# A change to a kernel

A Trainium2 kernel in raw Bass. Each change is traced through the code before it is run; then its result is given, and at the end why.

## The inputs

From the reference program:

~~~python
D_MODEL = 1024
BATCH = 1
SEQ = 512
DEPTH = 2
DEC_BATCH = 8
DEC_SEQ = 1
PAST_LEN = 512
PAGE_SIZE = 128
M_HEADS = 4
M_HEAD_DIM = 128
G_HEADS = 4
G_KEY_DIM = 64
G_VAL_DIM = 128
G_GATE_RANK = 16
G_GATE_TAU = 16.0
A_HEADS = 8
A_QK_DIM = 64
A_V_DIM = 128
CHUNK = 64
Q_BLOCK = 128
FFN_HIDDEN = 2816
CONV_WIDTH = 3
NORM_EPS = 1e-6
N_REC_LAYERS = (DEPTH + 1) // 2
N_ATT_LAYERS = DEPTH // 2
M_W = M_HEADS * M_HEAD_DIM
GK_W = G_HEADS * G_KEY_DIM
GV_W = G_HEADS * G_VAL_DIM
REC_IN_SIZES = (M_W, M_W, M_W, M_W, M_HEADS, M_HEADS, GK_W, GK_W, GV_W, GV_W, G_GATE_RANK)
REC_IN_W = sum(REC_IN_SIZES)
REC_OUT_W = M_W + GV_W
A_QK_W = A_HEADS * 2 * A_QK_DIM
A_V_W = A_HEADS * A_V_DIM
ATT_IN_W = 2 * A_QK_W + A_V_W
kernel_name = 'hybrid_mlstm_gla_diffattn_convffn_step'
~~~

The reference program's inputs, by name, type and shape:

~~~text
x_prompt: float32 [1, 512, 1024]
x_sample: float32 [8, 1, 1024]
state_mlstm_C: float32 [1, 8, 4, 128, 128]
state_mlstm_n: float32 [1, 8, 4, 128]
state_mlstm_m: float32 [1, 8, 4]
state_gla_S: float32 [1, 8, 4, 64, 128]
state_ffn_conv: float32 [2, 8, 2, 2816]
cache_k: float32 [1, 40, 128, 8, 128]
cache_v: float32 [1, 40, 128, 8, 128]
page_table: int32 [8, 4]
norm_mix_g: float32 [2, 1024]
norm_ffn_g: float32 [2, 1024]
rec_w_in: float32 [1, 1024, 3608]
rec_b_mgate: float32 [1, 8]
rec_w_gate_up: float32 [1, 16, 256]
rec_b_gate: float32 [1, 256]
rec_m_norm_g: float32 [1, 128]
rec_g_norm_g: float32 [1, 128]
rec_w_out: float32 [1, 1024, 1024]
att_w_in: float32 [1, 1024, 3072]
att_q_norm_g: float32 [1, 64]
att_k_norm_g: float32 [1, 64]
att_lambda_q1: float32 [1, 64]
att_lambda_k1: float32 [1, 64]
att_lambda_q2: float32 [1, 64]
att_lambda_k2: float32 [1, 64]
att_out_norm_g: float32 [1, 128]
att_w_out: float32 [1, 1024, 1024]
ffn_w_up: float32 [2, 1024, 2816]
ffn_w_gate: float32 [2, 1024, 2816]
ffn_conv_w: float32 [2, 3, 2816]
ffn_conv_b: float32 [2, 2816]
ffn_w_down: float32 [2, 2816, 1024]
~~~

## The kernel

This version passes the check below. Parts that the changes do not touch are left out, as marked.

~~~python
import math
from contextlib import ExitStack
import concourse.bass as bass
import numpy as np
from concourse import mybir
P = 128
D_MODEL, T, B = 1024, 512, 8
NT = T + B
HALF = NT // 2
KT = D_MODEL // P
M_HEADS, G_PAIRS, A_HEADS, A_QK = 4, 2, 8, 64
G_KEY = 64
FFN = 2816
FT = FFN // P
KD = FT // 2
PAGE, PAGES, POOL = 128, 4, 40
# ... lines 17 to 19 left out
LC_G = 128
NC_G = T // LC_G
BLK = 32
# ... lines 23 to 25 left out
NEG = -1e30
# ... lines 27 to 30 left out
RAW = 4
PHASES = [("rec_in", S_REC_IN, KT), ("rec_out", S_OUT, KT), ("ffn0", S_FFN, KT), ("down0", S_DOWN, KD),
          ("att_q", A_HEADS, KT), ("att_kv", 2 * A_HEADS, KT), ("att_out", S_OUT, KT), ("ffn1", S_FFN, KT), ("down1", S_DOWN, KD)]
FIRST_SLABS = [28, 0, 4, 8, 12]
HEAD_SLABS = [[13, 1, 5, 9, 24, 25], [14, 2, 6, 10, 26, 27], [15, 3, 7, 11, 16, 17], [18, 19, 20, 21, 22, 23]]
REC_TILES = FIRST_SLABS + sum(HEAD_SLABS, [])
PER_HEAD = len(HEAD_SLABS[0])
FIRST = {}
# ... lines 39 to 43 left out
PARAMS = [("g_mix0", KT), ("g_ffn0", KT), ("g_mix1", KT), ("g_ffn1", KT),
# ... lines 45 to 53 left out
    at, out = 0, {}
# ... lines 55 to 58 left out
class Steps:
    def __init__(self, sem, names):
        self.sem, self.names = sem, names.split()
        self.n = len(self.names)
    def at(self, name, r=0):
        return r * self.n + self.names.index(name) + 1
    def all(self, r):
        return r * self.n
def build(nc, a):
    F32, F32R, I32 = mybir.dt.float32, mybir.dt.float32r, mybir.dt.int32
    ALU, ACT, AX = mybir.AluOpType, mybir.ActivationFunctionType, mybir.AxisListType
    V, S, G, TE = nc.vector, nc.scalar, nc.gpsimd, nc.tensor
    ds = bass.ds
    ctx = ExitStack()
    with ctx:
        END = 229344
        def place(name, shape, dt=F32, at=None):
            size = 4 * int(np.prod(shape[1:]))
            size += -size % 32
            assert at[0] + size <= END, (name, at[0] + size)
            t = nc.alloc_sbuf_tensor_at(name, shape, dt, offset=at[0])
            at[0] += size
            return t
        def sem(name):
            return ctx.enter_context(nc.semaphore(name))
# ... lines 84 to 88 left out
        one = place("one", [P, 1], at=hold)
        conv_end = place("conv_end", [P, FT, 2 + B], at=hold)
        raw = place("raw", [P, RAW, KD * P], at=hold)
        w_hi = place("w_hi", [P, 2, KD * P], F32R, at=hold)
        w_lo = place("w_lo", [P, 2, KD * P], F32R, at=hold)
        pages_at = hold[0]
        k_pages = place("k_pages", [P, PAGES, D_MODEL], at=[pages_at])
# ... lines 96 to 100 left out
        at = [norm_at]
# ... lines 102 to 104 left out
        at = [region]
# ... lines 106 to 118 left out
        at = [work]
# ... lines 120 to 126 left out
        at = [work]
# ... lines 128 to 146 left out
        at = [region]
# ... lines 148 to 152 left out
        at = [region + 12 * NT * 4]
# ... lines 154 to 157 left out
        at = [rows_at]
# ... lines 159 to 161 left out
        at = [work]
# ... lines 163 to 171 left out
        at = [region]
# ... lines 173 to 180 left out
        at = [region]
        n_hi = place("n_hi", [P, KT, NT], F32R, at=at)
        n_lo = place("n_lo", [P, KT, NT], F32R, at=at)
        zq = place("zq", [P, A_HEADS, NT], at=at)
        catt = place("catt", [P, columns(CONSTS_ATT)[1]], at=at)
        ptab = place("ptab", [1, B * PAGES], I32, at=at)
        lam = place("lam", [P, 4], at=at)
        coef = place("coef", [P, 2], at=at)
        g_o2 = place("g_o2", [P, 1], at=at)
        qs = place("qs", [P, A_HEADS, B], at=at)
        ks = place("ks", [P, A_HEADS, B], at=at)
        vs = place("vs", [P, A_HEADS, B], at=at)
        qn = place("qn", [P, 2, NT], at=at)
        kn = place("kn", [P, 2, NT], at=at)
# ... lines 195 to 198 left out
        mx = place("mx", [P, 2, 2], at=at)
        sm = place("sm", [P, 2, 2], at=at)
        rs = place("rs", [P, 2, 2], at=at)
        s_sc = place("s_sc", [P, PAGES, 16], at=at)
        s_m = place("s_m", [P, 1], at=at)
        s_dm = place("s_dm", [P, 16], at=at)
        m_all = place("m_all", [P, B, 16], at=at)
        l_all = place("l_all", [P, B, 16], at=at)
        s_sum = place("s_sum", [P, 16], at=at)
        vn = place("vn", [P, NT], at=at)
        at_t = place("at_t", [P, 2, T], at=at)
        sq3 = place("sq3", [P, 3, NT], at=at)
# ... lines 211 to 219 stand in the diff
        o_rows = place("o_rows", [P, P], at=at)
        s_o = place("s_o", [P, 64], at=at)
        s_o2 = place("s_o2", [P, 64], at=at)
        s_r2 = place("s_r2", [P, 2, 64], at=at)
        ps = ctx.enter_context(nc.psum_tensor("ps", [P, 8, 512], F32))
        def p_(name, k=0, n=None):
            lo, hi = columns(PARAMS)[0][name]
            return par[:, lo + k:(hi if n is None else lo + k + n)]
        def c_(name):
            for table, t in ((CONSTS, cst), (CONSTS_REC, crec), (CONSTS_ATT, catt)):
                cols = columns(table)[0]
                if name in cols:
                    return t[:, cols[name][0]:cols[name][1]]
# ... lines 233 to 238 left out
        IDENT, ONES = c_("ident"), c_("ones")
# ... lines 240 to 244 left out
        crec_in, catt_in, ptab_in = sem("crec_in"), sem("catt_in"), sem("ptab_in")
# ... lines 246 to 259 left out
        nP = Steps(sem("norm_pe"), "sum")
        gtD = Steps(sem("gate_dve"), "f i neg lf b m lfm ms ri a nm r20 r21 r22 r23 s0 s1 s2 mo0")
        gtA = Steps(sem("gate_act"), "exp ln acol")
        gtP = Steps(sem("gate_pe"), "acol")
        mP = Steps(sem("mlstm_pe"), "bc0 bc1 bc2 bcs scores vtr ktr num0 st0 num1 st1 num2 st2 num3 st3 dens ssq")
        mA = Steps(sem("mlstm_act"), "ws wi en e kt vt abs abs_s sq lr rms")
        mD = Steps(sem("mlstm_dve"), "em qw ve p cn0 cn1 cn2 cn3 nend den rden h vw kw nw ns nq kv cs cq hs dn rd hs2 t mix")
        hA, hD = Steps(sem("mlstm_out_act"), "hi"), Steps(sem("mlstm_out_dve"), "lo")
# ... lines 268 to 273 left out
        fD = Steps(sem("ffn_dve"), "u t0 t1 s1 t2 s0 scaled prod lo")
        dA = Steps(sem("gla_decay_act"), "one same far near kend qe aend")
        dD = Steps(sem("gla_decay_dve"), "bc far near kend one qk_far qk_near kd qd")
        gP = Steps(sem("gla_pe"), "vt kdt nearA nearB far st vb oi os")
        gA = Steps(sem("gla_act"), "vt kdt far as diag osc")
        gD = Steps(sem("gla_dve"), "n16 n8 n4 n2 n1 n0 s0 s1 s2 s3 kv ss")
        gG = Steps(sem("gla_pool"), "dv sa")
        zG = Steps(sem("gla_zero"), "att")
        oP = Steps(sem("gla_out_pe"), "ssq0 ssq1")
        oA = Steps(sem("gla_out_act"), "sq0 sq1 lr0 rms0 lr1 rms1 hi0 hi1")
        oD = Steps(sem("gla_out_dve"), "tp0 t0 mix0 tp1 t1 mix1 lo0 lo1")
        small = Steps(sem("small"), "one eps")
        pads = Steps(sem("pads"), "pad")
        NEXT = "sqq lrq rq kr sqk vr lrk rk vt ssq ssk vtr qn kn"
# ... lines 288 to 304 stand in the diff
        past_out, past_in = sem("past_out"), sem("past_in")
        eA = Steps(sem("heads_act"), "hi0 hi1 hi2")
        eD = Steps(sem("heads_dve"), "lo0 lo1 lo2")
        block = ctx.enter_context(nc.Block())
        def wait(eng, steps, name, r=0):
            eng.wait_ge(steps.sem, steps.at(name, r))
        def is_a_wait(v):
            return not isinstance(v, int) or v > 0
        @block.sync
        def _(sp):
            def load_slab(name, nk, i, s):
# ... lines 316 to 320 left out
                sp.dma_start(raw[:, slot, 0:nk * P], a["w_" + name][4 * i + s]).then_inc(landed[slot], 16)
            def load_phase(name, groups):
                nk = dict((n, k) for n, _, k in PHASES)[name]
                first, end = groups
                if end - first <= 1:
                    for i in range(first, end):
# ... lines 327 to 348 left out
            def load_page(cache, buf, landed_, b, j, free=None):
                page = sp.value_load(ptab[0:1, ds(PAGES * b + j, 1)], min_val=0, max_val=POOL - 1)
# ... lines 351 to 392 left out
        def _(pe):
# ... lines 394 to 443 left out
            def slab_part(n, buf, ks, bank, hi=h_hi, lo=h_lo):
                if ks[0] == 0:
                    pe.wait_ge(lo_split, n + 1)
                for k in ks:
                    w = slice(k * P, (k + 1) * P)
                    for g in range(2):
                        for w_part, m_part in ((w_hi, hi), (w_hi, lo), (w_lo, hi)):
                            ins = TE.matmul(half(bank, g), w_part[:, buf, w], m_part[:, k, g * HALF:(g + 1) * HALF],
                                            start=k == 0 and w_part is w_hi and m_part is hi,
                                            stop=k == KT - 1 and w_part is w_lo)
                if KT - 1 in ks:
                    ins.then_inc(slab_done, 1)
# ... lines 456 to 474 left out
            for h in range(M_HEADS):
                q, k, v = z[:, h, :], z[:, 4 + h, :], z[:, 8 + h, :]
                first = len(FIRST_SLABS) + PER_HEAD * h
                def part(j, k0=0, k1=KT):
                    n = first + j
                    if k0 == 0:
                        pe.wait_ge(drained, n)
                    slab_part(n, n % 2, range(k0, k1), 2)
# ... lines 483 to 555 left out
            for p in range(G_PAIRS):
# ... lines 557 to 584 left out
                for c in range(NC_G):
                    for hh in range(2):
                        r = slice(64 * hh, 64 * hh + 64)
                        at_ = c * LC_G
# ... lines 589 to 635 left out
            out_ready = lambda k: (hD.sem, hD.at("lo")) if k < 4 else (oD.sem, oD.at(f"lo{k % 2}", (k - 4) // 2))
# ... lines 637 to 642 left out
            wait(pe, oD, "t1", G_PAIRS - 1)
# ... lines 644 to 650 left out
            project("att_q", A_HEADS, done=1, rooted=1)
            pe.wait_ge(catt_in, 16)
            HALVES = c_("ones_half")
# ... lines 654 to 657 left out
            def v_rows(steps):
                for c in range(4):
                    ins = TE.transpose(ps[:, 0, c * P:(c + 1) * P], vn[:, c * P:(c + 1) * P], IDENT)
                ins.then_inc(steps.sem, 1)
            slab = FIRST["att_kv"]
            pe.wait_ge(drained, FIRST["att_q"] + 5)
            pe.wait_ge(n_low, KT)
            slab_part(slab, slab % 2, range(KT // 2), 0, n_hi, n_lo)
            pe.wait_ge(drained, slab)
            wait(pe, lamD, "prod")
            TE.matmul(ps[:, 5, 0:2], ONES[0:64, :], lam[0:64, 0:2], start=True, stop=True).then_inc(lamP.sem, 1)
            wait(pe, bA, "sqs")
            TE.matmul(ps[:, 6, 0:64], HALVES, qs_r[:, :, :].rearrange("p h b -> p (h b)"), start=True,
                      stop=True).then_inc(bP.sem, 1)
            slab_part(slab, slab % 2, range(KT // 2, KT), 0, n_hi, n_lo)
# ... lines 673 to 681 stand in the diff
            def head(h, u, r_=None, first=False, last=False):
                sP_, sA_, sD_, r = (zP, zA, zD, 0) if last else (aP, aA, aD, h)
                n = FIRST["att_kv"] + 2 * (h + 1)
                bufs = (FIRST["att_kv"] % 2, (FIRST["att_kv"] + 1) % 2)
                def part(s, k0, k1):
                    if not last:
                        slab_part(n + s, bufs[s], range(k0, k1), 0, n_hi, n_lo)
                def scores(i):
# ... lines 690 to 696 stand in the diff
                    for c in range(i + 1):
                        ins = TE.transpose(ps[:, 4, c * P:(c + 1) * P], a_att[:, i % 2, c * P:(c + 1) * P], IDENT)
                    ins.then_inc(sP_.sem, 1)
                def values(i):
                    wait(pe, sA_, f"att{i}", r)
# ... lines 702 to 704 left out
                    ins.then_inc(sP_.sem, 1)
                if first:
                    wait(pe, bD, "kn")
                else:
                    wait(pe, aD, "kn", h - 1)
                scores(0)
                if first:
                    wait(pe, bA, "vt")
# ... lines 713 to 734 stand in the diff
                part(0, 4, 6)
                values(0)
                wait(pe, sA_, "ex1", r)
                scores(2)
                turn(1)
                part(0, 6, 8)
                values(1)
                wait(pe, sA_, "ex2", r)
                scores(3)
                turn(2)
                if not last:
                    wait(pe, sA_, "sqk", r)
                part(1, 0, 3)
                values(2)
                turn(3)
# ... lines 750 to 758 stand in the diff
                ins.then_inc(sP_.sem, 1)
                part(1, 6, 8)
                wait(pe, sD_, "dmx", r)
                TE.matmul(ps[:, 7, 0:16], ONES[0:16, :], s_dm[0:16, :], start=True, stop=True).then_inc(sP_.sem, 1)
                if not last:
                    wait(pe, sA_, "ex3", r)
                    sums(2, 1, sP_)
                wait(pe, sA_, "sqo", r)
                TE.matmul(ps[:, 4, :], ONES, sq3[:, 2, 0:T], start=True, stop=True).then_inc(sP_.sem, 1)
                if not last:
                    wait(pe, sA_, "vr", r)
                    v_rows(sP_)
                wait(pe, sA_, "se", r)
                wait(pe, sD_, "sub", r)
# ... lines 773 to 777 left out
                ins.then_inc(sP_.sem, 1)
                wait(pe, sD_, "ls", r)
                wait(pe, sA_, "ro", r)
                TE.matmul(ps[:, 4, 0:16], ONES, s_sum[:, :], start=True, stop=True).then_inc(sP_.sem, 1)
# ... lines 782 to 786 left out
            wait(pe, tD, "new1")
            TE.matmul(ps[:, 0, 0:P], ONES, s_new[:, :], start=True, stop=True).then_inc(tP.sem, 1)
# ... lines 789 to 839 left out
        def _(act):
# ... lines 841 to 913 left out
                        act.wait_ge(fD.sem, fD.at("s0", r))
                        S.activation(ge[:, :], cc[:, :], ACT.Gelu_apprx_tanh).then_inc(fA.sem, 1)
                    else:
                        act.wait_ge(fD.sem, fD.at("prod", r))
# ... lines 918 to 941 left out
            for h in range(M_HEADS):
                first = len(FIRST_SLABS) + PER_HEAD * h
# ... lines 944 to 983 left out
            def decays(p):
# ... lines 985 to 990 left out
                flat = lev[:, :, :].rearrange("p l t -> p (l t)")
# ... lines 992 to 1007 left out
            def scores(p):
                wait(act, gP, "far", p)
                wait(act, zG, "att")
                far = ps[:, 0:2, :].rearrange("p h (c t) -> p h c t", t=LC_G)
                for r, t in ((slice(0, 64), slice(64, 128)), (slice(0, 32), slice(32, 64)), (slice(64, 96), slice(96, 128))):
                    ins = S.copy(g_att[r, :, :, t], far[r, :, :, t])
                ins.then_inc(gA.sem, 1)
                S.activation(a_s[:, :], log_a[:, p, T:NT], ACT.Exp).then_inc(gA.sem, 1)
                wait(act, gD, "n0", p)
                for blk in range(4):
                    r = slice(blk * BLK, (blk + 1) * BLK)
                    ins = S.copy(g_att[r, :, :, r].rearrange("p h c t -> p (h c) t"),
                                 g_near[r, :, :, :].rearrange("p h c t -> p (h c) t"))
                ins.then_inc(gA.sem, 1)
# ... lines 1022 to 1029 left out
            def outputs(p, banks):
# ... lines 1031 to 1033 left out
                for hh in range(2):
                    wait(act, oD, f"mix{hh}", p)
                    S.copy(h_hi[:, 4 + 2 * p + hh, :], hn[:, hh, :]).then_inc(oA.sem, 1)
# ... lines 1037 to 1040 left out
            wait(act, mD, "mix", M_HEADS - 1)
            S.copy(h_hi[:, 0:4, :], z[:, 12:16, :]).then_inc(hA.sem, 1)
            scores(0)
# ... lines 1044 to 1047 left out
            scores(1)
# ... lines 1049 to 1057 left out
            S.preload_act_table_set(LN_EXP)
            wait(act, lamP, "sum")
            S.activation(lam[:, 2:4], ps[:, 5, 0:2], ACT.Exp).then_inc(lamA.sem, 1)
            def zq_of(h):
                return zq[:, h, :] if isinstance(h, int) else zq[:, ds(h, 1), :].rearrange("p o t -> p (o t)")
# ... lines 1063 to 1068 stand in the diff
            wait(act, bP, "ssq")
            rsqrt(two(rs3[:, 0, :]), pair(2), A_QK, bA, "lrq").then_inc(bA.sem, 1)
            act.wait_ge(slab_done, F_KV + 1)
# ... lines 1072 to 1077 stand in the diff
            wait(act, bP, "ssk")
            rsqrt(two(rs3[:, 1, :]), pair(4), A_QK, bA, "lrk").then_inc(bA.sem, 1)
            wait(act, bP, "vtr")
            S.copy(v_t2[:, 0, :, :].rearrange("p c v -> p (c v)"), ps[:, 0, :]).then_inc(bA.sem, 1)
# ... lines 1082 to 1091 stand in the diff
                    S.copy(at_t[:, k % 2, 0:(k + 1) * P], ps[:, 4, 0:(k + 1) * P]).then_inc(sA_.sem, 1)
# ... lines 1093 to 1102 stand in the diff
                copy_t(1)
                exps(2)
                if not last:
                    n0 = F_KV + 2 * (h + 1)
                    act.wait_ge(slab_done, n0 + 1)
                    S.copy(two(kraw[:, :]), pair(0)).then_inc(sA_.sem, 1)
                    S.activation(two(sq3[:, 1, :]), pair(0), ACT.Square).then_inc(sA_.sem, 1)
                    split("att_kv", i, 2 * (h0 + 2), KT)
                copy_t(2)
                exps(3)
                if last:
                    S.copy(n_hi[:, 0:4, 0:T], zq[:, 0:4, 0:T]).then_inc(eA.sem, 1)
                copy_t(3)
                if last:
                    S.copy(n_hi[:, 4:7, 0:T], zq[:, 4:7, 0:T]).then_inc(eA.sem, 1)
                wait(act, sP_, "v3", r)
                S.activation(sq3[:, 2, 0:T], ps[:, 5, :], ACT.Square).then_inc(sA_.sem, 1)
                if not last:
                    act.wait_ge(slab_done, n0 + 2)
                    act.wait_ge(vn_out, 16 * (h + 1))
                    wait(act, aG, "vs", h)
                    S.copy(two(vn[:, :]), pair(0)).then_inc(sA_.sem, 1)
# ... lines 1125 to 1131 stand in the diff
                wait(act, sP_, "sso", r)
                rsqrt(rs3[:, 2, 0:T], ps[:, 4, :], P, sA_, "lro", r).then_inc(sA_.sem, 1)
                if not last:
                    wait(act, sP_, "vtr", r)
                    S.copy(v_t2[:, 1 - u, :, :].rearrange("p c v -> p (c v)"), ps[:, 0, :]).then_inc(sA_.sem, 1)
                else:
                    wait(act, zD, "mix")
                    S.copy(n_hi[:, A_HEADS - 1, 0:T], zq[:, A_HEADS - 1, 0:T]).then_inc(eA.sem, 1)
                wait(act, sP_, "pv", r)
                if not (last or isinstance(h, int)) or h:
                    act.wait_ge(past_out, 16 * h)
                S.copy(o_row, ps[:, 6, 0:2 * P]).then_inc(sA_.sem, 1)
            head(0, 0, 0, 0)
            with act.Fori(0, (A_HEADS - 2) // 2) as i:
                for w in range(2):
# ... lines 1147 to 1154 stand in the diff
            rsqrt(s_r2[:, 1, :], ps[:, 6, 0:64], P, tA, "lr").then_inc(tA.sem, 1)
            wait(act, tD, "mix")
            S.copy(n_hi[:, :, T:NT], s_o2[:, :].rearrange("p (b h) -> p h b", b=B)).then_inc(tA.sem, 1)
            act.sem_inc(drained, 2 * A_HEADS)
            act.wait_ge(vn_out, 16 * A_HEADS)
# ... lines 1160 to 1163 left out
        def add_squares(eng, ops, r, c):
# ... lines 1165 to 1167 left out
            else:
                eng.wait_ge(summed, max(KT * r - 1, 0) + c)
                ops.tensor_tensor(ssum[:, :], ssum[:, :], sq[:, c % 2, :], ALU.add).then_inc(summed, 1)
        @block.vector
        def _(dve):
            def split(name, i, s, nk):
                n = FIRST[name] + s
                dve.wait_ge(hi_split, 4 * i + (n + 1))
                V.tensor_tensor(w_lo[:, n % 2, 0:nk * P], raw[:, n % RAW, 0:nk * P],
                                w_hi[:, n % 2, 0:nk * P].bitcast(F32), ALU.subtract).then_inc(lo_split, 1)
            def norm(gain):
                wait(dve, nA, "rms")
                def lo(c):
# ... lines 1181 to 1235 left out
            def ffn(layer):
                name = f"ffn{layer}"
                cw, cb, cs = (columns(PARAMS)[0][f"{n}{layer}"][0] for n in ("conv_w", "conv_b", "conv_s"))
                def drain(i, s):
# ... lines 1240 to 1255 left out
                        dve.wait_ge(fD.sem, fD.at("t0", r))
# ... lines 1257 to 1260 left out
                        dve.wait_ge(fD.sem, fD.at("s1", r))
# ... lines 1262 to 1265 left out
                    else:
# ... lines 1267 to 1271 left out
                        dve.wait_ge(fD.sem, fD.at("prod", r))
                        dve.sem_inc(drained, 2)
                        dve.wait_ge(fA.sem, fA.at("hi", r))
                        lo = a_lo[:, ds(m, 1), :] if not isinstance(m, int) else a_lo[:, m:m + 1, :]
# ... lines 1276 to 1302 left out
            V.tensor_tensor(r_s[:, 0:B], f_neg[:, T:NT], p_("m0")[0:4, :], ALU.add).then_inc(gtD.sem, 1)
# ... lines 1304 to 1323 left out
            def cols_(ap, n):
                return ap.unsqueeze(1).to_broadcast([P, n, ap.shape[1]])
            for h in range(M_HEADS):
# ... lines 1327 to 1346 left out
                flat = e_mat[:, :, :].rearrange("p c t -> p (c t)")
# ... lines 1348 to 1455 left out
            def near(p):
# ... lines 1457 to 1460 left out
                for n in range(len(NEAR) + 2):
                    if n % 3 == 0:
                        wait(dve, gP, "nearA" if n == 0 else "nearB", p)
                    part = ps[:, 3 + n // 3 * 2:5 + n // 3 * 2, (n % 3) * LC_G:(n % 3 + 1) * LC_G]
# ... lines 1465 to 1518 left out
            sample_states(1)
            outputs(1)
            walk(dve, "rec_out", split, out_drain("rec_out", 1, "g_ffn0", True))
            ffn(0)
# ... lines 1523 to 1528 stand in the diff
            V.tensor_scalar(lam[:, 0:1], lam[:, 0:1], LAM_INIT, None, ALU.add).then_inc(lamD.sem, 1)
            V.memset(coef[:, 0:1], 1.0).then_inc(lamD.sem, 1)
            wait(dve, lamD, "lam")
            V.tensor_copy(coef[:, 1:2], lam[:, 0:1]).then_inc(lamD.sem, 1)
            V.tensor_scalar(g_o2[:, :], p_("g_out"), 1.0 - LAM_INIT, None, ALU.mult).then_inc(lamD.sem, 1)
            dve.wait_ge(catt_in, 16)
# ... lines 1535 to 1544 stand in the diff
            wait(dve, bA, "rk")
            V.scalar_tensor_tensor(out=kn[:, 0, :], in0=kraw[:, :], scalar=p_("g_k"), in1=rs3[:, 1, :], op0=ALU.mult,
                                   op1=ALU.mult).then_inc(bD.sem, 1)
            def finish():
                V.memset(s_new[:, :], 0.0).then_inc(tD.sem, 1)
                wait(dve, aG, "vs", A_HEADS - 1)
                wait(dve, tD, "zero")
                for c in range(2):
                    g = slice(64 * c, 64 * c + 64)
                    V.tensor_tensor(s_new[g, :].rearrange("p (b h c) -> p b h c", b=B, c=2)[:, :, :, c],
                                    qs[g, :, :].rearrange("p h b -> p b h"), ks[g, :, :].rearrange("p h b -> p b h"),
                                    ALU.mult).then_inc(tD.sem, 1)
                for n, (start, end) in enumerate(((0, 4), (4, 7), (7, 8))):
                    wait(dve, eA, f"hi{n}")
                    V.tensor_tensor(n_lo[:, start:end, 0:T], zq[:, start:end, 0:T], n_hi[:, start:end, 0:T].bitcast(F32),
                                    ALU.subtract).then_inc(eD.sem, 1)
            def head(h, u, i, h0, last=False):
                sP_, sA_, sD_, r = (zP, zA, zD, 0) if last else (aP, aA, aD, h)
# ... lines 1563 to 1574 stand in the diff
                    wait(dve, sA_, f"ex{k}", r)
                    V.reciprocal(rs[:, b, :], sm[:, b, :]).then_inc(sD_.sem, 1)
                    wait(dve, sD_, f"r{k}", r)
                    V.tensor_tensor(rs[:, b, :], rs[:, b, :], coef[:, :], ALU.mult).then_inc(sD_.sem, 1)
                    wait(dve, sD_, f"rc{k}", r)
                    V.tensor_scalar(e_att[:, b, 1, w], e_att[:, b, 1, w], rs[:, b, 1:2], None, ALU.mult).then_inc(sD_.sem, 1)
                    wait(dve, sD_, f"e{k}", r)
                    if k >= 2:
                        wait(dve, sP_, f"t{k - 2}", r)
                    V.scalar_tensor_tensor(out=a_att[:, b, w], in0=e_att[:, b, 0, w], scalar=rs[:, b, 0:1],
# ... lines 1585 to 1624 stand in the diff
                V.tensor_tensor(s_sc[:, :, :], s_sc[:, :, :], cols_(ps[:, 7, 0:16], PAGES), ALU.subtract).then_inc(sD_.sem, 1)
                if not last:
                    split("att_kv", i, 2 * (h0 + 2) + 1, KT)
                wait(dve, sA_, "se", r)
                V.tensor_reduce(s_sum[:, :], s_sc[:, :, :].rearrange("p j k -> p k j"), AX.X, ALU.add).then_inc(sD_.sem, 1)
                if not last:
                    wait(dve, sA_, "rk", r)
                    if h0:
                        dve.wait_ge(kn_out, 16 * h)
                    V.scalar_tensor_tensor(out=kn[:, 1 - u, :], in0=kraw[:, :], scalar=p_("g_k"), in1=rs3[:, 1, :],
                                           op0=ALU.mult, op1=ALU.mult).then_inc(sD_.sem, 1)
                wait(dve, sA_, "ro", r)
                V.scalar_tensor_tensor(out=at_(zq, h, slice(0, T)), in0=ps[:, 5, :], scalar=g_o2[:, :], in1=rs3[:, 2, 0:T],
                                       op0=ALU.mult, op1=ALU.mult).then_inc(sD_.sem, 1)
                if last:
                    finish()
                wait(dve, sP_, "sum", r)
                V.tensor_copy(at_(l_all, h, slice(0, 16)), ps[:, 4, 0:16]).then_inc(sD_.sem, 1)
            head(0, 0, 0, 0)
            with dve.Fori(0, (A_HEADS - 2) // 2) as i:
                for w in range(2):
                    head(2 * i + (1 + w), 1 - w, i, 1 + w)
            head(A_HEADS - 1, 1, 0, A_HEADS - 1, last=True)
            m_, l_ = (t[:, :, :].rearrange("p b k -> p (b k)") for t in (m_all, l_all))
            new, w_past, w_new, m_both, total, out = (t[:, :] for t in s_w)
            def halves(t, c):
                return t.rearrange("p (k c) -> p k c", c=2)[:, :, c]
# ... lines 1652 to 1658 stand in the diff
            wait(dve, tA, "ex")
            V.tensor_tensor(total, l_, w_past, ALU.mult).then_inc(tD.sem, 1)
            wait(dve, tD, "l1")
            V.tensor_tensor(total, total, w_new, ALU.add).then_inc(tD.sem, 1)
            wait(dve, tD, "l2")
            V.reciprocal(total, total).then_inc(tD.sem, 1)
            V.tensor_tensor(new.rearrange("p (b h c) -> p b h c", b=B, c=2), w_new.rearrange("p (b h c) -> p b h c", b=B, c=2),
                            vs[:, :, :].rearrange("p h b -> p b h").unsqueeze(3).to_broadcast([P, B, A_HEADS, 2]),
                            ALU.mult).then_inc(tD.sem, 1)
            wait(dve, tP, "turn")
            V.tensor_tensor(out, ps[:, 1, 0:P], w_past, ALU.mult).then_inc(tD.sem, 1)
            wait(dve, tD, "o1")
            V.tensor_tensor(out, out, new, ALU.add).then_inc(tD.sem, 1)
            wait(dve, tD, "o2")
            V.tensor_tensor(out, out, total, ALU.mult).then_inc(tD.sem, 1)
            wait(dve, tD, "o3")
            V.tensor_scalar(s_o2[:, :], halves(out, 1), lam[:, 0:1], None, ALU.mult).then_inc(tD.sem, 1)
            wait(dve, tD, "c1")
            V.tensor_tensor(s_o[:, :], halves(out, 0), s_o2[:, :], ALU.subtract).then_inc(tD.sem, 1)
            wait(dve, tA, "rms")
            V.scalar_tensor_tensor(out=s_o2[:, :], in0=s_o[:, :], scalar=g_o2[:, :], in1=s_r2[:, 1, :], op0=ALU.mult,
                                   op1=ALU.mult).then_inc(tD.sem, 1)
            wait(dve, tA, "hi")
            V.tensor_tensor(n_lo[:, :, T:NT], s_o2[:, :].rearrange("p (b h) -> p h b", b=B), n_hi[:, :, T:NT].bitcast(F32),
                            ALU.subtract).then_inc(tD.sem, 1)
# ... lines 1684 to 1687 left out
        def _(pool):
            def times_rows(out, a_, row, n):
                return G.tensor_tensor(out, a_, row.unsqueeze(2).to_broadcast([P, B, n]), ALU.mult)
            def spread(out, row, n=B):
                return G.tensor_tensor(out, IDENT.unsqueeze(1).to_broadcast([P, n, P]),
                                       row.unsqueeze(2).to_broadcast([P, n, P]), ALU.mult)
# ... lines 1694 to 1734 left out
            for p in range(G_PAIRS):
# ... lines 1736 to 1742 left out
                if p == 0:
                    wait(pool, hD, "lo")
# ... lines 1745 to 1748 left out
                wait(pool, gD, "s3", p)
# ... lines 1750 to 1758 left out
            G.memset(ub[:, :, 0:2], 0.0).then_inc(pads.sem, 1)
            pool.wait_ge(fD.sem, fD.all(FT))
            pool.dma_start(a["o_conv"][0], conv_end[:, :, :]).then_inc(conv_out, 16)
            for c in range(KT):
# ... lines 1763 to 1775 stand in the diff
                    wait(pool, aD, "kn", h - 1)
                one_head = slice(h, h + 1) if isinstance(h, int) else ds(h, 1)
                G.tensor_copy(ks[:, one_head, :], kn[:, u:u + 1, T:NT]).then_inc(aG.sem, 1)
                pool.dma_start(a["o_k"][:, one_head, :], kn[:, u:u + 1, :]).then_inc(kn_out, 16)
                if first:
                    wait(pool, bA, "vr")
                else:
                    wait(pool, aA, "vr", h - 1)
                G.tensor_copy(vs[:, one_head, :], vn[:, T:NT].rearrange("p (o b) -> p o b", o=1)).then_inc(aG.sem, 1)
                pool.dma_start(a["o_v"][:, one_head, :], vn[:, :].rearrange("p (o t) -> p o t", o=1)).then_inc(vn_out, 16)
            head(0, 0, True)
# ... lines 1787 to 1793 stand in the diff
            pool.wait_ge(slab_done, FIRST["ffn1"])
            G.memset(ub[:, :, 0:2], 0.0).then_inc(pads.sem, 1)
            pool.wait_ge(fD.sem, fD.all(2 * FT))
            pool.dma_start(a["o_conv"][1], conv_end[:, :, :]).then_inc(conv_out, 16)
# ... lines 1798 to 1806 left out
            pool.wait_ge(kn_out, 16 * A_HEADS)
            pool.wait_ge(vn_out, 16 * A_HEADS)
# ... lines 1809 to 1816 left out
def rec_columns(w):
    last = np.zeros((w.shape[0], P), w.dtype)
    last[:, 0:4], last[:, 32:36], last[:, 64:80] = w[:, 2048:2052], w[:, 2052:2056], w[:, 3592:3608]
    return np.concatenate([w[:, 0:2048], w[:, 2056:3592], last], axis=1)
def constants():
    f = np.float32
    i = np.arange(P)
    before = (i[:, None] <= i[None, :])
    lo = i < 64
    causal_t = np.where(before, 0, NEG).astype(f)
# ... lines 1827 to 1829 left out
    at_, to_ = i[:, None] % BLK, np.arange(BLK)[None, :]
    near = [(at_ // (2 * m) == to_ // (2 * m)) & (at_ % (2 * m) < m) & (to_ % (2 * m) >= m) for m in NEAR + (1,)]
    near.append(at_ == to_)
    t = np.arange(T)
    cst = {"ident": np.eye(P), "ones": np.ones((P, P))}
# ... lines 1835 to 1841 stand in the diff
def kernel(**inputs):
    import concourse.bacc as bacc
    from concourse.bass_utils import run_bass_kernel_spmd
    v = {k: np.asarray(x) for k, x in inputs.items()}
    f = np.float32
# ... lines 1847 to 1852 left out
    cst, rec, att = constants()
# ... lines 1854 to 1876 left out
    att_kv = np.stack([att_in[A_HEADS:2 * A_HEADS], att_in[2 * A_HEADS:]], 1).reshape(2 * A_HEADS, P, D_MODEL)
    arrays = {
        "x": tokens, "cst": packed(CONSTS, cst), "crec": packed(CONSTS_REC, rec), "catt": packed(CONSTS_ATT, att),
        "par": packed(PARAMS, par),
        "w_rec_in": slabs(rec_columns(v["rec_w_in"][0]))[REC_TILES], "w_rec_out": slabs(v["rec_w_out"][0]),
        "w_att_q": att_in[:A_HEADS], "w_att_kv": np.concatenate([att_kv, slabs(v["att_w_out"][0])]),
# ... lines 1883 to 1886 left out
        "cache_k": v["cache_k"][0].reshape(POOL, PAGE, D_MODEL), "cache_v": v["cache_v"][0].reshape(POOL, PAGE, D_MODEL),
        "page_table": v["page_table"].reshape(1, B * PAGES),
    }
    outs = {"o_y": (P, KT, NT), "o_m": (4, 1 + B), "o_c": (P, M_HEADS, P), "o_cs": (P, M_HEADS, B, P),
            "o_n": (P, M_HEADS), "o_ns": (P, M_HEADS, B), "o_s": (P, G_PAIRS, P), "o_ss": (P, G_PAIRS, B, P),
            "o_k": (P, A_HEADS, NT), "o_v": (P, A_HEADS, NT), "o_conv": (2, P, FT, 2 + B), "o_conv_s1": (2, P, FT, B)}
    nc = bacc.Bacc("TRN2", target_bir_lowering=False, num_devices=1)
    aps = {}
    arrays = {n: np.ascontiguousarray(t) for n, t in arrays.items()}
    for n, t in arrays.items():
        aps[n] = nc.dram_tensor(f"in_{n}", t.shape, mybir.dt.from_np(t.dtype), kind="ExternalInput").ap()
# ... lines 1898 to 1903 stand in the diff
    o = {n: np.asarray(r[f"out_{n}"]) for n in outs}
    y = o["o_y"].transpose(2, 1, 0).reshape(NT, D_MODEL)
    k = o["o_k"].transpose(2, 1, 0)
    vv = o["o_v"].transpose(2, 1, 0)
    conv = o["o_conv"].transpose(0, 3, 2, 1).reshape(2, 2 + B, FFN)
    s1 = o["o_conv_s1"].transpose(0, 3, 2, 1).reshape(2, B, FFN)
    c = np.ascontiguousarray
    return (c(y[None, :T]), c(y[T:, None]),
# ... lines 1912 to 1917 left out
            c(conv[:, None, 0:2]), c(np.stack([s1, conv[:, 2:]], axis=2)))
~~~

## The check

Each version is built for the chip and then run in the instruction-level simulator with its race detector on. The run must end, and the outputs must be finite and agree with the reference within bounds. A version can fail by a data race, a semaphore race, a deadlock, NaN or inf, wrong values, a read of memory that it has not written, or a refusal by the build. The simulator fills memory that was never written with NaN and refuses most reads of bytes that still belong to an earlier tile.

## Change 1, to the kernel above

~~~diff
--- before.py
+++ after.py
@@ -211,9 +211,11 @@
         rs3 = place("rs3", [P, 3, NT], at=at)
         s_prod = place("s_prod", [P, D_MODEL], at=at)
         o_row = raw[:, 0, D_MODEL:D_MODEL + 2 * P]
-        qb = place("qb", [P, D_MODEL], at=at)
-        qd = place("qd", [P, A_HEADS, P], at=at)
-        qs_r, qs_t = (qd[:, n, 0:A_HEADS * B].rearrange("p (h b) -> p h b", b=B) for n in range(2))
+        qb = place("qb", [P, 2, D_MODEL], at=at)
+        g_qn = place("g_qn", [P, 1], at=at)
+        qs_r, qs_t = (raw[:, 1, D_MODEL + n * 64:D_MODEL + (n + 1) * 64].rearrange("p (h b) -> p h b", b=B) for n in range(2))
+        q_turned = raw[0:64, 2, D_MODEL:D_MODEL + P]
+        ident_r, mask_r = (w_hi[:, n, D_MODEL:D_MODEL + P] for n in range(2))
         at = [pages_at]
         s_new = place("s_new", [P, P], at=at)
         s_w = [place(f"s_w{i}", [P, P], at=at) for i in range(6)]
@@ -288,17 +290,18 @@
         def both(engine, names):
             last = " ".join(n for n in names.split() if n not in NEXT.split())
             return Steps(sem("att_" + engine), names), Steps(sem("last_" + engine), last)
-        aP, zP = both("pe", "s0 qb s1 ssq t0 v0 s2 t1 v1 s3 t2 v2 t3 v3 st mb ssk sso vtr pv sum")
-        aA, zA = both("act", "sqq ex0 qb att0 ex1 lrq rq att1 ex2 kr sqk att2 ex3 att3 sqo vr se lrk rk lro ro vt orow")
-        aD, zD = both("dve", "m0 x0 nx0 r0 rc0 e0 a0 m1 x1 nx1 mul0 r1 rc1 e1 a1 red0 m2 x2 nx2 mul1 r2 rc2 e2 a2 red1 "
-                      "m3 x3 nx3 mul2 r3 rc3 e3 a3 red2 mul3 red3 smax dmx qn msv sub ls kn mix lall")
-        aG = Steps(sem("att_pool"), "qd ks vs")
-        bP = Steps(sem("first_pe"), "sqs ssq ssk vtr")
-        bA = Steps(sem("first_act"), "sqs lrs rqs sqq lrq rq kr sqk vr lrk rk vt")
+        aP, zP = both("pe", "s0 s1 ssq t0 v0 s2 t1 v1 s3 t2 v2 t3 v3 st mb ssk sso vtr pv sum")
+        aA, zA = both("act", "sqq ex0 ex1 att0 lrq rq att1 ex2 kr sqk att2 ex3 att3 sqo vr se lrk rk lro ro vt orow")
+        aD, zD = both("dve", "x0 mul0 r0 rc0 e0 a0 x1 red0 r1 rc1 e1 a1 mul1 x2 red1 r2 rc2 e2 a2 mul2 "
+                      "x3 red2 r3 rc3 e3 a3 mul3 red3 smax dmx qn msv sub ls kn mix lall")
+        aG = Steps(sem("att_pool"), "ks vs")
+        q_out, q_in = sem("q_out"), [sem("q_in0"), sem("q_in1")]
+        bP = Steps(sem("first_pe"), "sqs ssq turn ssk vtr")
+        bA = Steps(sem("first_act"), "sqs mask lrs rqs sqq lrq rq kr sqk turned vr lrk rk vt")
         bD = Steps(sem("first_dve"), "qs qn kn")
         lamP = Steps(sem("lam_pe"), "sum")
         lamA = Steps(sem("lam_act"), "exp")
-        lamD = Steps(sem("lam_dve"), "prod sub lam c0 c1 go")
+        lamD = Steps(sem("lam_dve"), "prod gq sub lam c0 c1 go")
         tP = Steps(sem("soft_pe"), "new turn ssq")
         tA = Steps(sem("soft_act"), "ex sq lr rms hi")
         tD = Steps(sem("soft_dve"), "zero new0 new1 newc mt d1 d2 l1 l2 r v1 o1 o2 o3 c1 a mix lo")
@@ -673,9 +676,12 @@
             wait(pe, bA, "sqq")
             sums(2, 0, bP)
             wait(pe, bA, "rqs")
-            slab_part(slab + 1, (slab + 1) % 2, range(KT), 6, n_hi, n_lo)
-            wait(pe, bA, "sqk")
+            slab_part(slab + 1, (slab + 1) % 2, range(KT // 2), 6, n_hi, n_lo)
+            wait(pe, bD, "qs")
             wait(pe, lamA, "exp")
+            TE.transpose(ps[0:64, 5, 0:P], qs[:, :, :].rearrange("p h b -> p (h b)"), IDENT).then_inc(bP.sem, 1)
+            slab_part(slab + 1, (slab + 1) % 2, range(KT // 2, KT), 6, n_hi, n_lo)
+            wait(pe, bA, "turned")
             sums(4, 1, bP)
             wait(pe, bA, "vr")
             v_rows(bP)
@@ -690,7 +696,9 @@
                     for c in range(2):
                         g = slice(64 * c, 64 * c + 64)
                         ins = TE.matmul(ps[:, 2 + c, 0:(i + 1) * P], qn[g, u, i * P:(i + 1) * P],
-                                        kn[g, u, 0:(i + 1) * P], start=True, stop=True)
+                                        kn[g, u, 0:(i + 1) * P], start=True, stop=False)
+                    for c in range(2):
+                        ins = TE.matmul(ps[:, 2 + c, i * P:(i + 1) * P], ident_r, mask_r, start=False, stop=True)
                     ins.then_inc(sP_.sem, 1)
                 def turn(i):
                     wait(pe, sD_, f"a{i}", r)
@@ -713,22 +721,13 @@
                 else:
                     wait(pe, aA, "vt", h - 1)
                 part(0, 0, 2)
-                if first:
-                    wait(pe, bA, "rqs")
-                    wait(pe, aG, "qd", 0)
-                else:
+                wait(pe, sA_, "ex0", r)
+                scores(1)
+                part(0, 2, 4)
+                if not first:
                     wait(pe, aA, "orow", h - 1)
                     wait(pe, aD, "lall", h - 1)
-                    wait(pe, aG, "qd", h)
-                for g in range(2):
-                    ins = TE.matmul(ps[:, 6 + g, :], ONES, qd[:, 4 * g:4 * g + 4, :].rearrange("p h k -> p (h k)"),
-                                    start=True, stop=True)
-                ins.then_inc(sP_.sem, 1)
-                part(0, 2, 4)
-                wait(pe, sA_, "ex0", r)
-                scores(1)
                 if not last:
-                    wait(pe, sA_, "qb", r)
                     wait(pe, sA_, "sqq", r)
                     sums(6, 0, sP_)
                 turn(0)
@@ -750,9 +749,7 @@
                 part(1, 3, 6)
                 values(3)
                 wait(pe, sD_, "red3", r)
-                if last:
-                    wait(pe, sA_, "qb", r)
-                else:
+                if not last:
                     wait(pe, sA_, "rq", r)
                 for j in range(PAGES):
                     ins = TE.transpose(ps[0:16, 6, j * P:(j + 1) * P], s_sc[:, j, :], IDENT)
@@ -1063,6 +1060,9 @@
             F_KV = FIRST["att_kv"]
             act.wait_ge(drained, F_KV)
             S.activation(qs_r[:, :, :], zq[:, :, T:NT], ACT.Square).then_inc(bA.sem, 1)
+            act.wait_ge(catt_in, 16)
+            S.copy(ident_r, IDENT)
+            S.copy(mask_r, c_("causal")).then_inc(bA.sem, 1)
             wait(act, bP, "sqs")
             rsqrt(qs_t[:, :, :].rearrange("p h b -> p (h b)"), ps[:, 6, 0:64], A_QK, bA, "lrs").then_inc(bA.sem, 1)
             S.activation(sq3[:, 0, :], zq[:, 0, :], ACT.Square).then_inc(bA.sem, 1)
@@ -1072,6 +1072,8 @@
             S.copy(two(kraw[:, :]), pair(0)).then_inc(bA.sem, 1)
             S.activation(two(sq3[:, 1, :]), pair(0), ACT.Square).then_inc(bA.sem, 1)
             split("att_kv", 0, 2, KT)
+            wait(act, bP, "turn")
+            S.copy(q_turned, ps[0:64, 5, 0:P]).then_inc(bA.sem, 1)
             act.wait_ge(slab_done, F_KV + 2)
             S.copy(two(vn[:, :]), pair(6)).then_inc(bA.sem, 1)
             split("att_kv", 0, 3, KT)
@@ -1082,10 +1084,10 @@
             def head(h, u, i, h0, last=False):
                 sP_, sA_, sD_, r = (zP, zA, zD, 0) if last else (aP, aA, aD, h)
                 def exps(k):
-                    wait(act, sD_, f"nx{k}", r)
+                    wait(act, sD_, f"x{k}", r)
                     for c in range(2):
                         ins = S.activation(e_att[:, k % 2, c, 0:(k + 1) * P], ps[:, 2 + c, 0:(k + 1) * P], ACT.Exp,
-                                           bias=mx[:, k % 2, c:c + 1], scale=A_QK ** -0.5, accum_out=sm[:, k % 2, c:c + 1])
+                                           bias=mx[:, k % 2, c:c + 1], scale=-1.0, accum_out=sm[:, k % 2, c:c + 1])
                     ins.then_inc(sA_.sem, 1)
                 def copy_t(k):
                     wait(act, sP_, f"t{k}", r)
@@ -1093,10 +1095,8 @@
                 if not last:
                     S.activation(sq3[:, 0, :], zq_of(h + 1), ACT.Square).then_inc(sA_.sem, 1)
                 exps(0)
-                wait(act, sP_, "qb", r)
-                S.copy(qb[:, :].rearrange("p (n k) -> p n k", n=2), ps[:, 6:8, :]).then_inc(sA_.sem, 1)
+                exps(1)
                 copy_t(0)
-                exps(1)
                 if not last:
                     wait(act, sP_, "ssq", r)
                     rsqrt(two(rs3[:, 0, :]), pair(6), A_QK, sA_, "lrq", r).then_inc(sA_.sem, 1)
@@ -1125,7 +1125,7 @@
                     split("att_kv", i, 2 * (h0 + 2) + 1, KT)
                 wait(act, sD_, "sub", r)
                 flat = s_sc[:, :, :].rearrange("p j k -> p (j k)")
-                S.activation(flat, flat, ACT.Exp, scale=A_QK ** -0.5).then_inc(sA_.sem, 1)
+                S.activation(flat, flat, ACT.Exp, scale=-1.0).then_inc(sA_.sem, 1)
                 if not last:
                     wait(act, sP_, "ssk", r)
                     rsqrt(two(rs3[:, 1, :]), pair(2), A_QK, sA_, "lrk", r).then_inc(sA_.sem, 1)
@@ -1147,8 +1147,8 @@
                     head(2 * i + (1 + w), 1 - w, i, 1 + w)
             head(A_HEADS - 1, 1, 0, A_HEADS - 1, last=True)
             wait(act, tD, "d2")
-            S.activation(s_w[1][:, :], s_w[1][:, :], ACT.Exp, scale=A_QK ** -0.5)
-            S.activation(s_w[2][:, :], s_w[2][:, :], ACT.Exp, scale=A_QK ** -0.5).then_inc(tA.sem, 1)
+            S.activation(s_w[1][:, :], s_w[1][:, :], ACT.Exp, scale=-1.0)
+            S.activation(s_w[2][:, :], s_w[2][:, :], ACT.Exp, scale=-1.0).then_inc(tA.sem, 1)
             wait(act, tD, "a")
             S.activation(s_r2[:, 0, :], s_o[:, :], ACT.Square).then_inc(tA.sem, 1)
             wait(act, tP, "ssq")
@@ -1523,6 +1523,7 @@
             walk(dve, "down0", split, down_drain("down0", 2, "g_mix1"))
             walk(dve, "att_q", split, q_drain)
             V.tensor_tensor(lam[0:64, 0:2], p_("lam_q")[0:64, :], p_("lam_k")[0:64, :], ALU.mult).then_inc(lamD.sem, 1)
+            V.tensor_scalar(g_qn[:, :], p_("g_q"), -(A_QK ** -0.5), None, ALU.mult).then_inc(lamD.sem, 1)
             wait(dve, lamA, "exp")
             V.tensor_tensor(lam[:, 0:1], lam[:, 2:3], lam[:, 3:4], ALU.subtract).then_inc(lamD.sem, 1)
             wait(dve, lamD, "sub")
@@ -1535,10 +1536,11 @@
             def at_(t, h, w=slice(0, NT)):
                 return t[:, h, w] if isinstance(h, int) else t[:, ds(h, 1), w].rearrange("p o t -> p (o t)")
             wait(dve, bA, "rqs")
-            V.scalar_tensor_tensor(out=qs[:, :, :], in0=zq[:, :, T:NT], scalar=p_("g_q"), in1=qs_t[:, :, :], op0=ALU.mult,
+            wait(dve, lamD, "gq")
+            V.scalar_tensor_tensor(out=qs[:, :, :], in0=zq[:, :, T:NT], scalar=g_qn[:, :], in1=qs_t[:, :, :], op0=ALU.mult,
                                    op1=ALU.mult).then_inc(bD.sem, 1)
             wait(dve, bA, "rq")
-            V.scalar_tensor_tensor(out=qn[:, 0, :], in0=zq[:, 0, :], scalar=p_("g_q"), in1=rs3[:, 0, :], op0=ALU.mult,
+            V.scalar_tensor_tensor(out=qn[:, 0, :], in0=zq[:, 0, :], scalar=g_qn[:, :], in1=rs3[:, 0, :], op0=ALU.mult,
                                    op1=ALU.mult).then_inc(bD.sem, 1)
             split("att_kv", 0, 2, KT)
             split("att_kv", 0, 3, KT)
@@ -1563,12 +1565,7 @@
                 def stats(k):
                     wait(dve, sP_, f"s{k}", r)
                     s = ps[:, 2:4, :]
-                    V.tensor_tensor(s[:, :, k * P:(k + 1) * P], s[:, :, k * P:(k + 1) * P], cols_(c_("causal"), 2),
-                                    ALU.add).then_inc(sD_.sem, 1)
-                    wait(dve, sD_, f"m{k}", r)
-                    V.tensor_reduce(mx[:, k % 2, :], s[:, :, 0:(k + 1) * P], AX.X, ALU.max).then_inc(sD_.sem, 1)
-                    wait(dve, sD_, f"x{k}", r)
-                    V.tensor_scalar(mx[:, k % 2, :], mx[:, k % 2, :], -(A_QK ** -0.5), None, ALU.mult).then_inc(sD_.sem, 1)
+                    V.tensor_reduce(mx[:, k % 2, :], s[:, :, 0:(k + 1) * P], AX.X, ALU.min).then_inc(sD_.sem, 1)
                 def combine(k):
                     b = k % 2
                     w = slice(0, (k + 1) * P)
@@ -1585,40 +1582,40 @@
                                            in1=e_att[:, b, 1, w], op0=ALU.mult, op1=ALU.subtract).then_inc(sD_.sem, 1)
                 def page(j):
                     if j == 0:
-                        wait(dve, sA_, "qb", r)
+                        dve.wait_ge(q_in[u], 16 * i + 16 * (h0 // 2 + 1))
                     else:
                         wait(dve, sD_, f"red{j - 1}", r)
                     dve.wait_ge(k_in[j], 16 * h + 16)
-                    V.tensor_tensor(s_prod[:, :], k_pages[:, j, :], qb[:, :], ALU.mult).then_inc(sD_.sem, 1)
+                    V.tensor_tensor(s_prod[:, :], k_pages[:, j, :], qb[:, u, :], ALU.mult).then_inc(sD_.sem, 1)
                 def scores(j):
                     wait(dve, sD_, f"mul{j}", r)
                     V.tensor_reduce(s_sc[:, j, :], s_prod[:, :].rearrange("p (h d) -> p h d", d=A_QK), AX.X,
                                     ALU.add).then_inc(sD_.sem, 1)
                 stats(0)
+                page(0)
                 combine(0)
                 stats(1)
-                page(0)
+                scores(0)
                 combine(1)
-                scores(0)
+                page(1)
                 stats(2)
-                page(1)
+                scores(1)
                 combine(2)
-                scores(1)
+                page(2)
                 stats(3)
-                page(2)
+                scores(2)
                 combine(3)
-                scores(2)
                 page(3)
                 scores(3)
                 if not last:
                     split("att_kv", i, 2 * (h0 + 2), KT)
                 wait(dve, sP_, "st", r)
-                V.tensor_reduce(s_m[0:16, :], ps[0:16, 6, :], AX.X, ALU.max).then_inc(sD_.sem, 1)
+                V.tensor_reduce(s_m[0:16, :], ps[0:16, 6, :], AX.X, ALU.min).then_inc(sD_.sem, 1)
                 wait(dve, sD_, "smax", r)
                 V.tensor_scalar(s_dm[0:16, :], IDENT[0:16, 0:16], s_m[0:16, :], None, ALU.mult).then_inc(sD_.sem, 1)
                 if not last:
                     wait(dve, sA_, "rq", r)
-                    V.scalar_tensor_tensor(out=qn[:, 1 - u, :], in0=at_(zq, h + 1), scalar=p_("g_q"), in1=rs3[:, 0, :],
+                    V.scalar_tensor_tensor(out=qn[:, 1 - u, :], in0=at_(zq, h + 1), scalar=g_qn[:, :], in1=rs3[:, 0, :],
                                            op0=ALU.mult, op1=ALU.mult).then_inc(sD_.sem, 1)
                 wait(dve, sP_, "mb", r)
                 V.tensor_copy(at_(m_all, h, slice(0, 16)), ps[:, 7, 0:16]).then_inc(sD_.sem, 1)
@@ -1652,7 +1649,7 @@
             wait(dve, tP, "new")
             V.tensor_copy(new, ps[:, 0, 0:P]).then_inc(tD.sem, 1)
             wait(dve, tD, "newc")
-            V.tensor_tensor(m_both, m_, new, ALU.max).then_inc(tD.sem, 1)
+            V.tensor_tensor(m_both, m_, new, ALU.min).then_inc(tD.sem, 1)
             wait(dve, tD, "mt")
             V.tensor_tensor(w_past, m_, m_both, ALU.subtract).then_inc(tD.sem, 1)
             V.tensor_tensor(w_new, new, m_both, ALU.subtract).then_inc(tD.sem, 1)
@@ -1763,13 +1760,21 @@
                 add_squares(pool, G, 2, c)
             pool.wait_ge(slab_done, FIRST["att_q"])
             pool.dma_start(catt[:, :], a["catt"]).then_inc(catt_in, 16)
-            def head(h, u, first=False):
+            def head(h, u, first=False, last=False):
+                def query_row(b, to):
+                    one = slice(b, b + 1) if isinstance(b, int) else ds(b, 1)
+                    pool.dma_start(qb[:, to, :].rearrange("p (h k) -> p h k", k=P),
+                                   a["q_rows"][:, one, :].rearrange("h o k -> o h k").to_broadcast([P, A_HEADS, P]))\
+                        .then_inc(q_in[to], 16)
                 if first:
-                    wait(pool, bD, "qs")
-                else:
-                    wait(pool, aP, "qb", h - 1)
-                row = qs[:, :, h] if isinstance(h, int) else qs[:, :, ds(h, 1)].rearrange("p h o -> p (h o)")
-                spread(qd[:, :, :], row, A_HEADS).then_inc(aG.sem, 1)
+                    wait(pool, bA, "turned")
+                    pool.dma_start(a["q_rows"].rearrange("h b k -> (h b) k"), q_turned).then_inc(q_out, 16)
+                    pool.wait_ge(q_out, 16)
+                    query_row(0, 0)
+                    query_row(1, 1)
+                elif not last:
+                    wait(pool, aD, "mul3", h - 1)
+                    query_row(h + 1, 1 - u)
                 if first:
                     wait(pool, bD, "kn")
                 else:
@@ -1787,7 +1792,7 @@
             with pool.Fori(0, (A_HEADS - 2) // 2) as i:
                 for w in range(2):
                     head(2 * i + (1 + w), 1 - w)
-            head(A_HEADS - 1, 1)
+            head(A_HEADS - 1, 1, last=True)
             pool.wait_ge(kn_out, 16 * A_HEADS)
             for c in range(KT):
                 add_squares(pool, G, 3, c)
@@ -1835,7 +1840,7 @@
     rec = {"causal_T": causal_t, "ones_lo": np.tile(lo, (P, 1)), "ones_hi": np.tile(~lo, (P, 1)),
            "sel_head": sel.reshape(P, -1), "near": np.concatenate(near, axis=1),
            "reset_m": np.tile(t % LC_M != 0, (P, 1))}
-    att = {"causal": causal_t.T, "ones_half": lo[:, None] == lo[None, :]}
+    att = {"causal": -causal_t.T, "ones_half": lo[:, None] == lo[None, :]}
     return cst, rec, att
 def packed(table, parts):
     return np.ascontiguousarray(np.concatenate([np.asarray(parts[n], np.float32) for n, _ in table], axis=1))
@@ -1898,6 +1903,7 @@
     for n, shape in outs.items():
         aps[n] = nc.dram_tensor(f"out_{n}", shape, mybir.dt.float32, kind="ExternalOutput").ap()
     aps["rows"] = nc.dram_tensor("rows", (M_HEADS, 2, B, P), mybir.dt.float32, kind="Internal").ap()
+    aps["q_rows"] = nc.dram_tensor("q_rows", (A_HEADS, B, P), mybir.dt.float32, kind="Internal").ap()
     aps["past"] = nc.dram_tensor("past", (B, P, 2 * P), mybir.dt.float32, kind="Internal").ap()
     build(nc, aps)
     r = run_bass_kernel_spmd(nc, [{f"in_{n}": t for n, t in arrays.items()}], core_ids=[0]).results[0]
~~~

### Trace

1. Hunks in order.
- Placement: `qd` goes, `qb` becomes [P, 2, D_MODEL], and `g_qn` is added. `qs_r`/`qs_t` move to raw slot 1 columns 1024..1151, `q_turned` to raw slot 2, and `ident_r`/`mask_r` to w_hi buffers 0 and 1, same columns.
- Step lists: aP, aA, aD, aG, bP, bA and lamD are rewritten; `q_out` and `q_in[0..1]` are added.
- PE preamble: a transpose of qs goes into bank 5, and slab F_KV+1 is split in halves.
- PE scores: two mask matmuls accumulate in banks 2 and 3. The head loses the qb matmuls in banks 6 and 7.
- ACT: ident and mask copies, the `turned` copy, exps with scale -1.0, exps(1) moved before copy_t(0), and final exps with -1.0.
- DVE: `g_qn`, qs and qn scaled by it, min for max, stats as one op, pages 0 to 2 moved earlier.
- Pool: `query_row` DMAs replace `spread`.
- Host: causal is negated; DRAM `q_rows` is added.

2. Space. qb was 4096 bytes and qd 8*128*4 = 4096; the new qb is 8192 and g_qn pads to 32. Growth is 32 bytes. The base offset is in omitted lines, so no total can be formed.

3. Are the borrowed columns in range and free? KD*P = 1408, and 1024+128 = 1152 fits. During attention, splits and loads use nk = KT, columns 0..1023. `o_row` is slot 0, 1024..1279, while the new names use slots 1 and 2. The previous users are down0 slabs, full width. ACT writes only after `act.wait_ge(drained, F_KV)`, by which time all down0 and att_q slabs have been split, multiplied and drained. The next full-width user is down1, behind all 44 ffn1 slabs. No overlap.

4. DVE names against code. stats(0) x0; page(0) mul0; combine(0) r0 rc0 e0 a0; stats(1) x1; scores(0) red0; combine(1) r1 rc1 e1 a1; page(1) mul1; x2; red1; r2..a2; mul2; x3; red2; r3..a3; mul3; red3; then smax dmx qn msv sub ls kn mix lall. This equals the list. lamD: prod, gq, sub, lam, c0, c1, go matches too.

5. PE: s0, s1, ssq, t0, v0, s2, t1, v1, s3, t2, v2, t3, v3, st, mb, ssk, sso, vtr, pv, sum, as listed. ACT: sqq ex0 ex1 att0 lrq rq att1 ex2 kr sqk att2 ex3 att3 sqo vr and onward, as listed. bA: sqs, mask, lrs, rqs, sqq, lrq, rq, kr, sqk, turned, vr, lrk, rk, vt agrees. The last-head lists drop exactly the NEXT names guarded by `if not last`.

6. Signs. qn carries -(64^-0.5), so a score is s' = -scale*s. Causal is now +1e30 where key > query. The min of s' is minus the scaled max, and exp(-s' + min) is the old exponent; masked entries give exp(-1e30) = 0. Pages: min, subtract, exp(-x). New token: `m_both` is the min, and differences are exponentiated with -1.0. m_all and `new` carry the same scaling because qs uses g_qn. Every scale site has been changed.

7. Mask matmul. ident.T @ mask gives mask[q, k] in columns i*P..(i+1)*P, the diagonal block. start=True clears bank 2+c and sets the bits of columns 0..(i+1)P; start=False adds on set columns. Each c has its own bank, so neither clear hurts the other. Off-diagonal columns get no stop=True; per the Trainium skill's PSUM page last_mm has no observable effect. How the simulator treats the missing stop is not shown. Operands are both F32R, written by a ScalarE copy in that dtype; 1e30 is finite. Could the full-height matmul collide with a 64-row one in the same bank? They share array rows, and matmuls start and complete in order.

8. Is the mask written before scores(0)? ACT increments `mask` before lrs; PE waited for bA rqs and later turned. Closed, with `act.wait_ge(catt_in, 16)` ahead of the copy.

9. Preamble cycle? DVE qs needs rqs and gq, and gq precedes the lamA wait. PE waits qs and exp, then transposes; ACT waits `turn` after split 2, which of PE needs only slab_done F_KV+1. PE runs its second half without ACT, then waits turned before sums(4, 1) overwrites bank 5. The lam sum in bank 5 was read under lamA exp. No cycle.

10. Query rows. q_rows[h, b, k] holds qs of head h, sample b; `query_row(b)` broadcasts [8, 128] to all partitions, the old qb layout. The write is completed by `pool.wait_ge(q_out, 16)` before the reads.
Semaphores: head 0 u=0 waits q_in[0] >= 16. h=1 (i=0, h0=1): q_in[1] >= 16. h=2 (i=0, h0=2): q_in[0] >= 32. h=3 (i=1): q_in[1] >= 32. h=6 (i=2, h0=2): 32+32 = 64, row 6 is the fourth on q_in[0]. h=7 (i=0, h0=7): 16*4 = 64, the fourth on q_in[1]. All match.
Reuse: Pool head 1 waits mul3 of head 0, then writes buffer 0 with row 2. Head 6 waits mul3 of head 5, then writes buffer 1 with row 7. Two DMAs on one semaphore are never in flight together.

11. Head order. Does exps(1) ahead of copy_t(0) block? x1 needs s1; PE scores(1) needs ex0 only; combine(0) needs ex0. No loop. page(0) now precedes combine(0) and needs k_in[0] >= 16h+16. SP's order for that load is left out, so only the printed part can be closed: Pool's query DMA for h was issued during head h-1 after mul3.

12. Banks. scores(1) overwrites banks 2 and 3 after ex0, itself after x0. ssq in banks 6 and 7 waits orow and lall of h-1; in the first head, vr was waited. st waits rq when not last, and the last head has no ssq. turn(0) in bank 4 follows lall h-1, or in the first head bD kn, which follows rk. e_att buffer 1 in exps(1): its last reader, combine(3) of h-1, is covered by ACT's t3 wait.

13. s_sc and s_prod. red0 of head h overwrites s_sc[0], whose last readers are pv and ls of h-1; DVE waited `sum` of h-1, which comes after both. s_prod is read and written by DVE only; within a head the mul-to-red and the red-to-mul pairs have waits, and across heads DVE waited `st` of h-1, which comes after red3.

14. Weighing. No printed line yields a fault. The riskiest access is the qb double buffer filled by DMA, closed by `wait(pool, aD, "mul3", h - 1)` and the q_in counts. Residual risks are the unseen SP load order, the unformed space total with 32 bytes added, and the partially stopped accumulation. The forecast is a pass.

Verdict before the run: it passes the check (chance of passing: 82 in 100).

### Result

The version passed the check. It also gave the right result on a Trainium2 chip.

## Why change 1 passed

A near version failed with a semaphore race:

~~~text
SemaphoreRace: DVE (I-9474) waits for semaphore $182 q_in >= 16, which can be met by Pool (I-10646) (incremented it to 16) and also by Pool (I-10647) (incremented it to 32): on hardware the wait may pass after either.
~~~

From that version to this one:

~~~diff
--- before.py
+++ after.py
@@ -296,5 +296,5 @@
                       "x3 red2 r3 rc3 e3 a3 mul3 red3 smax dmx qn msv sub ls kn mix lall")
         aG = Steps(sem("att_pool"), "ks vs")
-        q_out, q_in = sem("q_out"), sem("q_in")
+        q_out, q_in = sem("q_out"), [sem("q_in0"), sem("q_in1")]
         bP = Steps(sem("first_pe"), "sqs ssq turn ssk vtr")
         bA = Steps(sem("first_act"), "sqs mask lrs rqs sqq lrq rq kr sqk turned vr lrk rk vt")
@@ -1583,5 +1583,5 @@
                 def page(j):
                     if j == 0:
-                        dve.wait_ge(q_in, 16 * h + 16)
+                        dve.wait_ge(q_in[u], 16 * i + 16 * (h0 // 2 + 1))
                     else:
                         wait(dve, sD_, f"red{j - 1}", r)
@@ -1766,5 +1766,5 @@
                     pool.dma_start(qb[:, to, :].rearrange("p (h k) -> p h k", k=P),
                                    a["q_rows"][:, one, :].rearrange("h o k -> o h k").to_broadcast([P, A_HEADS, P]))\
-                        .then_inc(q_in, 16)
+                        .then_inc(q_in[to], 16)
                 if first:
                     wait(pool, bA, "turned")
~~~

The easiest place to break is head 0. Pool issues `query_row(0, 0)` and `query_row(1, 1)` back to back, with no wait between them, and DVE needs only the first before it reads `qb[:, u, :]`.

The near version counted both on one `q_in`, and DVE waited `q_in, 16 * h + 16`. Its message says the wait for >= 16 "can be met by" Pool I-10646 and also by I-10647; these are likely the two first rows. That rule comes from the message. The Trainium skill's DMA page gives the chip side: each DMA issued by Pool posts 16 increments from engines that finish independently. A count of 16 can therefore mix parts of two transfers while row 0 is incomplete.

Here `.then_inc(q_in[to], 16)` gives each buffer its own semaphore. Rows 0, 2, 4, 6 count on `q_in[0]` and rows 1, 3, 5, 7 on `q_in[1]`. The wait `16 * i + 16 * (h0 // 2 + 1)` gives 16, 32, 48, 64 on each.

Within one semaphore, Pool's `wait(pool, aD, "mul3", h - 1)` holds row h + 1 until DVE has waited for row h - 1 and finished its multiplications. The same wait protects the buffer from being overwritten early. `pool.wait_ge(q_out, 16)` orders the DRAM write before the reads.

The trace in hindsight. The forecast was right. Step 10 decided it: it gives each row its semaphore, counts the waits and notes that "Two DMAs on one semaphore are never in flight together". It does not say that one shared semaphore would fail at head 0.

Step 11 is false in "the query DMA for h was issued during head h-1 after mul3": row 1 is issued in Pool's first head with no mul3 wait, and for h >= 2 the wait is for mul3 of head h - 2.

The SP load order in step 11 and the space total in step 2 rested on left-out lines; the missing `stop=True` in step 7 was left open. The pass settles the build, space and simulator doubts for this version. The correct chip run supports the accumulation separately.

To carry over. When a change prefetches into two buffers by DMA, check whether two transfers can be in flight on one semaphore while a reader waits for only the first. If so, give each buffer its own semaphore and recount the wait for the first, middle and last trips.
